# A change to a kernel

A Trainium2 kernel in Tile. Each change is traced through the code before it is run; then its result is given, and at the end why.

## The inputs

From the reference program:

~~~python
D_MODEL = 1024
BATCH = 1
SEQ = 512
DEPTH = 1
CHUNK = 64
CONV_CH = D_MODEL
CONV_WIDTH = 31
SG_WIDTH = D_MODEL
SG_HEADS = 8
SG_HEAD_DIM = SG_WIDTH // SG_HEADS
SG_BLOCK = 128
N_GROUPS = 4
EXPERTS_PER_GROUP = 8
N_EXPERTS = N_GROUPS * EXPERTS_PER_GROUP
TOP_K = 2
D_EXPERT = D_MODEL // 2
EXPERT_BLOCK = 256
IN_COLS = 2 * CONV_CH + 2 * SG_WIDTH + 2 * D_MODEL
EPS = 1e-6
N_HEADS_A = 8
HEAD_DIM_A = 64
N_IDX_HEADS = 16
IDX_DIM = 64
TOPK_MAX = 256
N_HEADS_B = 8
QK_NOPE_DIM = 64
QK_ROPE_DIM = 32
V_DIM_B = 64
Q_LORA = 384
KV_LORA = 256
D_MIX = N_HEADS_A * HEAD_DIM_A + N_HEADS_B * V_DIM_B
D_FF = 2816
ROPE_THETA = 10000.0
Q_BLOCK = 128
PROJ_SIZES = (
    N_HEADS_A * HEAD_DIM_A,
    HEAD_DIM_A,
    HEAD_DIM_A,
    N_IDX_HEADS * IDX_DIM,
    IDX_DIM,
    N_IDX_HEADS,
    Q_LORA,
    KV_LORA,
    QK_ROPE_DIM,
)
D_PROJ = sum(PROJ_SIZES)
_drawn_inputs = setup_inputs
def setup_inputs(seed=0):
    out = dict(first_inputs(seed))
    for name, value in second_inputs(seed + 1).items():
        if name != "x":
            out[name + "_2"] = value
    return out
def setup_inputs(seed=0):
    import zlib
    import numpy as np
    out = dict(_drawn_inputs(seed))
    spreads = {}
    factors = {'conv_ln_g': 2.897,
     'sg_ln_g': 3.708,
     'sg_ln_b': 3.307,
     'b_sg': 4.55,
     'b_router_group': 3.818,
     'b_router_expert': 4.312,
     'g_q_lat_2': 5.801,
     'g_kv_lat_2': 3.269,
     'g_ffn2_2': 3.158}
    for name, (base, spread) in spreads.items():
        noise = np.random.default_rng([zlib.crc32(name.encode()), seed]).standard_normal(out[name].shape)
        drawn = base * np.exp(spread * noise) if base else spread * noise
        out[name] = __import__('jax').numpy.asarray(drawn.astype(out[name].dtype))
    for name, factor in factors.items():
        out[name] = (out[name] * factor).astype(out[name].dtype)
    return out
~~~

## The kernel

This version passes the check below. Parts that the changes do not touch are left out, as marked.

~~~python
import math
from contextlib import ExitStack
import concourse.bass as bass
import concourse.tile as tile
from concourse import mybir
F32 = mybir.dt.float32
F32R = mybir.dt.float32r
I32 = mybir.dt.int32
AF = mybir.ActivationFunctionType
ALU = mybir.AluOpType
AX = mybir.AxisListType.X
DRAM = bass.MemoryType.DRAM
PSUM = bass.MemoryType.PSUM
T, D = 512, 1024
NT = T // 128
ND = D // 128
NE, NG, EG, DE = 32, 4, 8, 512
FF = 2816
NF = FF // 128
CW = 31
EPS = 1e-6
BIG = 1.0e30
TAKEN = -3.0e38
TOPK = 128
CONV_LATER = 2000
MOE_LOADS, MOE_FIRST = 16,20
NI, HA, HB = 16, 8, 8
IDX_SCALE = (NI * 64) ** -0.5
OOB = 1 << 20
VECS = [("norm_mix_g", 8), ("b_in", 48), ("conv_b", 8), ("conv_ln_g", 8), ("conv_ln_b", 8),
        ("b_conv_out", 8), ("b_sg_out", 8), ("b_out", 8), ("norm_ffn_g", 8), ("norm_final_g", 8),
        ("g_ffn1_2", 8), ("g_mix_2", 8), ("g_ffn2_2", 8), ("g_final_2", 8), ("g_q_lat_2", 3),
        ("g_kv_lat_2", 2), ("conv_w", 8 * CW)]
VOFF, _o = {}, 0
for _n, _w in VECS:
    VOFF[_n] = _o
    _o += _w
NV = _o
C_ID, C_U, C_IE, C_ID32, C_ID4, C_TOK, NC_ = 0, 128, 256, 288, 320, 324, 328
class Blocks:
    def __init__(self, tiles, n, w=512):
        self.tiles, self.n, self.w, self.per = tiles, n, w, 2048 // w
    def __getitem__(self, k):
        t, j = divmod(k, self.per)
        return self.tiles[t][:, j * self.w:(j + 1) * self.w]
class Stream:
    def __init__(self, net, items, loads, ahead):
        self.net, self.items, self.loads, self.ahead = net, items, loads, ahead
        self.raw, self.q, self.nl, self.ns, self.at = {}, [], 0, 0, 0
    def load(self, n):
        while self.nl < min(n, len(self.items)):
            key, fetch, _ = self.items[self.nl]
            if key not in self.raw:
                self.raw[key] = fetch()
            self.nl += 1
    def split(self, n):
        while self.ns < min(n, len(self.items)):
            self.load(self.ns + 1)
            key, _, view = self.items[self.ns]
            self.q.append(self.net.wtile(view(self.raw[key])))
            self.ns += 1
    def __next__(self):
        self.at += 1
        self.load(self.at + self.loads)
        self.split(self.at + self.ahead)
        return self.q.pop(0)
class Net:
    def __init__(self, tc, ctx, A, out):
        self.tc, self.nc, self.A, self.out, self.ctx = tc, tc.nc, A, out, ctx
        nc = self.nc
        ec = ctx.enter_context
        self.const = ec(tc.tile_pool(name="const", bufs=1))
        self.p8 = ec(tc.tile_pool(name="p8", bufs=16))
        self.p4 = ec(tc.tile_pool(name="p4", bufs=4))
        self.p2 = ec(tc.tile_pool(name="p2", bufs=5))
        self.wp = ec(tc.tile_pool(name="wp", bufs=3))
        self.sm = ec(tc.tile_pool(name="sm", bufs=2))
        self.pp = ec(tc.tile_pool(name="pp", bufs=8, space=PSUM))
        self.dr = ec(tc.tile_pool(name="dr", bufs=1, space=DRAM))
        c = self.const
        self.x = c.tile([128, ND, T], F32, name="x")
        for k in range(ND):
            nc.sync.dma_start(self.x[:, k, :], A["x"][:, k, :])
        self.vec = c.tile([128, NV], F32, name="vec")
        nc.scalar.dma_start(self.vec, A["vec"])
        self.cc = c.tile([128, NC_], F32, name="cc")
        nc.scalar.dma_start(self.cc, A["cc"])
        self.ident = self.cc[:, C_ID:C_ID + 128]
        self.ones = c.tile([128, 128], F32, name="ones")
        nc.vector.memset(self.ones, 1.0)
        self.table = self.dr.tile([T * NE, 4], I32, name="table")
        self.hrow = self.dr.tile([T, D], F32, name="hrow")
        self.yrow = self.dr.tile([2 * T, D], F32, name="yrow")
        self.pay = c.tile([128, NT, 2, 4], I32, name="pay")
    def v(self, name, k):
        o = VOFF[name] + k
        return self.vec[:, o:o + 1]
    def t8(self, shape, dt=F32):
        return self.p8.tile(shape, dt, name="t8", tag="t8")
    def t4(self, shape, dt=F32):
        return self.p4.tile(shape, dt, name="t4", tag="t4")
    def t2(self, n=512, dt=F32):
        return self.p2.tile([128, n], dt, name="t2", tag="t2")
    def s(self, name, shape, dt=F32, bufs=None):
        return self.sm.tile(shape, dt, name=name, tag=name, bufs=bufs)
    def keep(self, name, shape, dt=F32):
        return self.ph.tile(shape, dt, name=name, tag=name, bufs=1)
    def phase(self):
        return self.tc.tile_pool(name="ph", bufs=1)
    def ps(self):
        return self.pp.tile([128, 512], F32, name="ps", tag="ps")
    def blocks(self, n, dt=F32, w=512):
        return Blocks([self.t8([128, 2048], dt) for _ in range(-(-n * w // 2048))], n, w)
    def hilo(self, hi, lo, src):
        nc = self.nc
        nc.scalar.copy(hi, src)
        nc.vector.tensor_tensor(lo, src, hi.bitcast(F32), op=ALU.subtract)
    def wtile(self, view):
        shape = list(view.shape)
        wh = self.wp.tile(shape, F32R, name="wh", tag="wh")
        wl = self.wp.tile(shape, F32R, name="wl", tag="wl")
        self.hilo(wh, wl, view)
        return wh, wl
    def stream(self, items, loads=4, ahead=2):
        return Stream(self, items, loads, ahead)
    def load8(self, src):
        def f():
            r = self.t8(list(src.shape))
            self.nc.sync.dma_start(r, src)
            return r
        return f
    def load4(self, src):
        def f():
            r = self.t4(list(src.shape))
            self.nc.sync.dma_start(r, src)
            return r
        return f
    def stat_items(self, name, src, ncol):
        return [((name, m // 2), self.load8(src[m // 2]),
                 (lambda r, h=m % 2: r[:, :, h * 128:h * 128 + 128])) for m in ncol]
    def mm3(self, acc, a, b, first, last):
        mm = self.nc.tensor.matmul
        mm(acc, a[1], b[0], start=first, stop=False)
        mm(acc, a[0], b[1], start=False, stop=False)
        mm(acc, a[0], b[0], start=False, stop=last)
    def rsqrt(self, v, n, nm):
        nc = self.nc
        sq = self.s("rs", [128, 8])[:, :n]
        r0 = self.s("r0", [128, 8])[:, :n]
        t = self.s("rt", [128, 8])[:, :n]
        r = self.s(nm, [128, n])
        nc.scalar.activation(sq, v, AF.Sqrt)
        nc.vector.reciprocal(r0, sq)
        nc.vector.tensor_tensor(t, r0, r0, op=ALU.mult)
        nc.vector.tensor_tensor(t, t, v, op=ALU.mult)
        nc.vector.tensor_scalar(t, t, -0.5, 1.5, op0=ALU.mult, op1=ALU.add)
        nc.vector.tensor_tensor(r, r0, t, op=ALU.mult)
        return r
    def colsum(self, sq):
        p = self.ps()
        for i in range(NT):
            self.nc.tensor.matmul(p[:, 2 * i:2 * i + 2], sq[:, i * 128:i * 128 + 128],
                                  self.ones[:, 0:2], start=True, stop=True)
        return p[:, 0:8].rearrange("p (a b) -> p a b", b=2)[:, :, 0]
    def rows(self, r):
        p = self.ps()
        for i in range(NT):
            self.nc.tensor.matmul(p[:, i * 128:i * 128 + 128],
                                  r[:, i:i + 1].to_broadcast([128, 128]), self.ident,
                                  start=True, stop=True)
        return p
    def bcast(self, r, nm):
        o = self.keep(nm, [128, 512])
        self.nc.scalar.copy(o, self.rows(r))
        return o
    def sumsq(self, blocks, n, psum=False):
        nc = self.nc
        acc = self.t2()
        for k in range(n):
            if k == 0:
                nc.scalar.activation(acc, blocks(k), AF.Square)
            else:
                t = self.t2()
                nc.scalar.activation(t, blocks(k), AF.Square)
                nc.vector.tensor_tensor(acc, acc, t, op=ALU.add)
        return acc
    def rstd(self, acc, n, nm):
        nc = self.nc
        v = self.s("var", [128, NT])
        nc.vector.tensor_scalar(v, self.colsum(acc), 1.0 / n, EPS, op0=ALU.mult, op1=ALU.add)
        return self.rsqrt(v, NT, nm)
    def norm_first(self, gname):
        nc = self.nc
        acc = self.sumsq(lambda k: self.x[:, k, :], ND)
        rt = self.rstd(acc, D, "rtok")
        rbc = self.bcast(rt, "rbc")
        xh, xl = self.blocks(ND, F32R), self.blocks(ND, F32R)
        for k in range(ND):
            t = self.t2()
            nc.vector.scalar_tensor_tensor(t, self.x[:, k, :], self.v(gname, k), rbc,
                                           op0=ALU.mult, op1=ALU.mult)
            self.hilo(xh[k], xl[k], t)
        return xh, xl
    def norm(self, gname, keep=True):
        nc = self.nc
        acc = self.sumsq(lambda k: self.x[:, k, :], ND)
        xh, xl = self.blocks(ND, F32R), self.blocks(ND, F32R)
        for k in range(ND):
            g = self.v(gname, k)
            nc.scalar.mul(xh[k], self.x[:, k, :], g)
            nc.vector.scalar_tensor_tensor(xl[k], self.x[:, k, :], g, xh[k].bitcast(F32),
                                           op0=ALU.mult, op1=ALU.subtract)
        rt = self.rstd(acc, D, "rtok")
        return xh, xl, rt, self.bcast(rt, "rbc") if keep else self.rows(rt)
    def mixer(self):
        nc, A = self.nc, self.A
        mul, add, sub = ALU.mult, ALU.add, ALU.subtract
        xh, xl = self.norm_first("norm_mix_g")
        w1 = A["w_in"]
        order = list(range(16))
        items = self.stat_items("w1", w1, range(16))
        for c in range(8, 12):
            for h in range(2):
                items.append((("w1", c), self.load8(w1[c]),
                              (lambda r, h=h: r[:, 4 * h:4 * h + 4, :])))
        items += self.stat_items("w1", w1, range(24, 48))
        for nm in ("w_sg_out", "w_conv_out", "w_out"):
            items += self.stat_items(nm, A[nm], range(8))
        st = self.stream(items)
        def proj():
            wh, wl = next(st)
            acc = self.ps()
            for k in range(ND):
                self.mm3(acc, (wh[:, k], wl[:, k]), (xh[k], xl[k]), k == 0, k == ND - 1)
            return acc
        y = self.blocks(ND)
        for c in range(ND):
            a1 = proj()
            a2 = proj()
            if c % 3 == 0:
                gps = self.t8([128, 3, 544])
                nc.gpsimd.memset(gps[:, :, 0:32], 0.0)
            gp = gps[:, c % 3, :]
            t2 = self.t2()
            nc.scalar.activation(t2, a2, AF.Sigmoid, bias=self.v("b_in", 8 + c))
            nc.vector.scalar_tensor_tensor(gp[:, 32:544], a1, self.v("b_in", c), t2, op0=add, op1=mul)
            with self.tc.high_priority(offset=-CONV_LATER):
                for j in range(CW):
# ... lines 249 to 264 left out
        V = [v2[i // 2][:, i % 2, :] for i in range(NT)]
# ... lines 266 to 314 left out
        def proj2(rh, rl):
            wh, wl = next(st)
            acc = self.ps()
            for k in range(ND):
                self.mm3(acc, (wh[:, k], wl[:, k]), (rh[k], rl[k]), k == 0, k == ND - 1)
            return acc
        for m in range(ND):
            acc = proj2(sh, sl)
            nc.vector.scalar_tensor_tensor(gb[m], acc, self.v("b_sg_out", m), gb[m], op0=add, op1=mul)
        sm = self.t2()
        nc.vector.tensor_tensor(sm, y[0], y[1], op=add)
        for k in range(2, ND):
# ... lines 327 to 329 left out
        for k in range(ND):
            nc.vector.scalar_tensor_tensor(y[k], mean, -1.0 / D, y[k], op0=mul, op1=add)
        acc = self.sumsq(lambda k: y[k], ND)
        rc = self.bcast(self.rstd(acc, D, "rconv"), "rbc2")
        yh, yl = self.blocks(ND, F32R), self.blocks(ND, F32R)
        for k in range(ND):
            nc.vector.tensor_tensor(y[k], y[k], rc, op=mul)
            nc.scalar.activation(y[k], y[k], AF.Silu, bias=self.v("conv_ln_b", k), scale=self.v("conv_ln_g", k))
            self.hilo(yh[k], yl[k], y[k])
        mh, ml = self.blocks(ND, F32R), self.blocks(ND, F32R)
        for m in range(ND):
            acc = proj2(yh, yl)
# ... lines 342 to 350 left out
    def slots(self):
        nc = self.nc
        ini = self.t2(T * NE // 128 * 4, I32)
        ini4 = ini.rearrange("p (a c) -> p a c", c=4)
        nc.gpsimd.memset(ini4[:, :, 0:2], OOB)
        nc.gpsimd.memset(ini4[:, :, 2:4], 0)
        nc.gpsimd.dma_start(self.table.rearrange("(p a) c -> p (a c)", p=128), ini)
        tok = self.cc[:, C_TOK:C_TOK + NT].rearrange("p (i o) -> p i o", o=1)
        for j in range(2):
            nc.vector.tensor_copy(self.pay[:, :, j, 0:1], tok)
            nc.vector.tensor_scalar(self.pay[:, :, j, 1:2], tok, float(j * T), None, op0=ALU.add)
            nc.vector.memset(self.pay[:, :, j, 3:4], 0)
    def weights(self, e, ws):
        items = []
        gv, uv, dv = (w.rearrange("(k p) f -> p k f", p=128) for w in ws)
        for kq in range(4):
            for nm, src in (("g", gv), ("u", uv)):
                h = kq // 2
                items.append(((nm, e, h), self.load8(src[:, 4 * h:4 * h + 4, :]),
                              (lambda r, q=kq % 2: r[:, 2 * q:2 * q + 2, :])))
        for k in range(4):
            items.append((("d", e, k // 2), self.load8(dv[:, 2 * (k // 2):2 * (k // 2) + 2, :]),
                          (lambda r, q=k % 2: r[:, q:q + 1, :])))
        return items[0:8], items[8:12]
    def moe_stream(self):
        A = self.A
        self.W3 = (A["w_gate"], A["w_up"], A["w_down"])
        wi = [self.weights(e, [w[e] for w in self.W3]) for e in range(NE)]
        items = list(wi[0][0])
        for e in range(NE):
            items += (wi[e + 1][0] if e + 1 < NE else []) + wi[e][1]
        self.mst = self.stream(items, loads=MOE_LOADS)
        self.mst.load(MOE_FIRST)
    def moe(self):
        nc, A, tc = self.nc, self.A, self.tc
        mul, add, sub = ALU.mult, ALU.add, ALU.subtract
        wr = self.keep("wr", [128, ND, NG + NE])
        nc.gpsimd.dma_start(wr, A["w_router"])
        br = self.keep("br", [128, NG + NE])
        nc.gpsimd.dma_start(br, A["b_router"].partition_broadcast(128))
        W = NG + NE
        lg = [self.ps() for _ in range(NT)]
        hT = self.blocks(ND)
        acc = self.t2()
        for k in range(ND):
            nc.scalar.mul(hT[k], self.x[:, k, :], self.v("norm_ffn_g", k))
            t = acc if k == 0 else self.t2()
            nc.scalar.activation(t, self.x[:, k, :], AF.Square)
            if k:
                nc.vector.tensor_tensor(acc, acc, t, op=add)
            for i in range(NT):
                nc.tensor.matmul(lg[i][:, 0:W], hT[k][:, i * 128:i * 128 + 128], wr[:, k, :],
                                 start=k == 0, stop=k == ND - 1)
        rt = self.rstd(acc, D, "rtok")
        L = self.keep("lg", [128, NT, W])
        for i in range(NT):
            nc.vector.scalar_tensor_tensor(L[:, i, :], lg[i][:, 0:W], rt[:, i:i + 1], br, op0=mul, op1=add)
        hrow, yrow, table, pay = self.hrow, self.yrow, self.table, self.pay
        for i in range(NT):
            ht = self.t4([128, D])
            for h in range(2):
                p = self.ps()
                for k in range(4):
                    nc.tensor.transpose(p[:, k * 128:k * 128 + 128],
                                        hT[4 * h + k][:, i * 128:i * 128 + 128], self.ident)
                nc.scalar.mul(ht[:, h * 512:h * 512 + 512], p, rt[:, i:i + 1])
            nc.scalar.dma_start(hrow[i * 128:i * 128 + 128, :], ht)
        def small(nm, w, dt=F32):
            return self.keep(nm, [128, NT, w], dt)
        def col(off, w):
            return self.cc[:, off:off + w].rearrange("p (o w) -> p o w", o=1).to_broadcast([128, NT, w])
        def bc(t, w):
            return t.to_broadcast([128, NT, w])
        def red(nm, src, op):
            o = small(nm, 1)
            nc.vector.tensor_reduce(o, src, axis=AX, op=op)
            return o
        def first(nm, src, mx, w, desc):
            e = small(nm, w)
            nc.vector.tensor_tensor(e, src, bc(mx, w), op=ALU.is_equal)
            nc.vector.tensor_tensor(e, e, col(desc, w), op=mul)
            m = red(nm + "m", e, ALU.max)
            nc.vector.tensor_tensor(e, e, bc(m, w), op=ALU.is_equal)
            return e
        G, E = L[:, :, 0:NG], L[:, :, NG:W]
        gm = red("gm", G, ALU.max)
        go = first("go", G, gm, NG, C_ID4)
        gx = small("gx", NG)
        nc.vector.tensor_tensor(gx, G, bc(gm, NG), op=sub)
        nc.scalar.activation(gx, gx, AF.Exp)
        gs = red("gs", gx, ALU.add)
        gw = small("gw", 1)
        nc.vector.reciprocal(gw, gs)
        nc.vector.tensor_scalar(go, go, -1.0, BIG, op0=add, op1=mul)
        Em = small("Em", NE)
        E4 = E.rearrange("p i (g e) -> p i g e", e=EG)
        M4 = Em.rearrange("p i (g e) -> p i g e", e=EG)
        g4 = go.rearrange("p i (g o) -> p i g o", o=1)
        for i in range(NT):
            nc.vector.tensor_tensor(M4[:, i], E4[:, i], g4[:, i].to_broadcast([128, NG, EG]), op=add)
        m1 = red("m1", Em, ALU.max)
        o1 = first("o1", Em, m1, NE, C_ID32)
        nc.vector.scalar_tensor_tensor(Em, o1, -2.0 * BIG, Em, op0=mul, op1=add)
        m2 = red("m2", Em, ALU.max)
        o2 = first("o2", Em, m2, NE, C_ID32)
        d = small("d", 1)
        nc.vector.tensor_tensor(d, m2, m1, op=sub)
        nc.scalar.activation(d, d, AF.Exp)
        ds = small("ds", 1)
        nc.vector.tensor_scalar(ds, d, 1.0, None, op0=add)
        nc.vector.reciprocal(ds, ds)
        nc.vector.tensor_tensor(ds, ds, gw, op=mul)
        O = small("O", NE)
        nc.vector.tensor_tensor(O, o1, o2, op=add)
        P = small("P", NE)
        nc.vector.memset(P[:, 0, :], 0.0)
# ... lines 467 to 469 left out
        fl = "p i e -> p (i e)"
        nc.tensor.matmul(rk[:, 0:128], self.cc[:, C_U:C_U + 128], O.rearrange(fl), start=True, stop=False)
        nc.tensor.matmul(rk[:, 0:128], self.ones, P.rearrange(fl), start=False, stop=True)
        row = small("row", NE)
        nc.vector.scalar_tensor_tensor(row, rk[:, 0:128].rearrange("p (i e) -> p i e", e=NE), float(NE),
                                       col(C_IE, NE), op0=mul, op1=add)
        payf = pay.bitcast(F32)
        dest = self.keep("dest", [128, NT, 2], I32)
        tmp = small("tmp", NE)
        for j, o in enumerate((o1, o2)):
            nc.vector.tensor_tensor(tmp, row, o, op=mul)
            rr = red("rr%d" % j, tmp, ALU.add)
# ... lines 482 to 484 left out
        NR = T * NE
        prev = []
        for i in range(NT):
            for j in range(2):
                ins = nc.gpsimd.indirect_dma_start(
                    table, bass.IndirectOffsetOnAxis(ap=dest[:, i, j:j + 1], axis=0),
                    pay[:, i, j, :], None, bounds_check=NR - 1, oob_is_err=False)
                for q in prev:
                    tc.declare_no_dep(ins.ins, q.ins, reason="distinct rows")
                prev.append(ins)
        cn = self.ps()
        nc.tensor.matmul(cn[:, 0:NE], self.ones, O[:, NT - 1, :], start=True, stop=False)
        nc.tensor.matmul(cn[:, 0:NE], self.ones, P[:, NT - 1, :], start=False, stop=True)
        cm = self.keep("cm", [128, 4])
        nc.vector.tensor_reduce(cm[:, 0:1], cn[:, 0:NE], axis=AX, op=ALU.max)
        nc.vector.tensor_scalar(cm[:, 1:2], cm[:, 0:1], 128.5, 1.0, op0=ALU.is_gt, op1=add)
        for q in (256.5, 384.5):
            nc.vector.tensor_scalar(cm[:, 2:3], cm[:, 0:1], q, None, op0=ALU.is_gt)
            nc.vector.tensor_tensor(cm[:, 1:2], cm[:, 1:2], cm[:, 2:3], op=add)
        rounds = self.keep("rounds", [128, 1], I32)
        tab = self.keep("tab", [128, NE, 4], I32)
        trow = table.rearrange("(r e) c -> r (e c)", e=NE)
        nc.gpsimd.dma_start(tab.rearrange("p e c -> p (e c)"), trow[0:128, :])
        xts = [self.t8([128, D]) for b in range(2)]
        for b in range(2):
            nc.gpsimd.memset(xts[b], 0.0)
        st = self.mst
        a = self.expert_up(st, xts[0], tab[:, 0, :], hrow)
        for e in range(NE):
            aT = self.expert_tr(a)
            if e + 1 < NE:
                a = self.expert_up(st, xts[(e + 1) % 2], tab[:, e + 1, :], hrow)
            self.expert_down(st, aT, tab[:, e, :], yrow)
        tc.keep_in_program_order(nc.vector.tensor_copy(rounds, cm[:, 1:2]))
        nr = nc.values_load(rounds[0:1, 0:1], min_val=1, max_val=NT)
        with tc.For_i(1, nr, 1) as b:
            with tc.For_i(0, NE, 1) as e:
                tb = self.keep("tabx", [128, 4], I32)
                nc.sync.dma_start(tb, trow[bass.ds(b * 128, 128), bass.ds(e * 4, 4)])
                ws = [w[bass.ds(e, 1)].rearrange("o k f -> (o k) f") for w in self.W3]
                st = self.stream(sum(self.weights(0, ws), []))
                aT = self.expert_tr(self.expert_up(st, xts[0], tb, hrow))
                self.expert_down(st, aT, tb, yrow)
        for i in range(NT):
            ya, yb = self.t4([128, D]), self.t4([128, D])
            nc.sync.dma_start(ya, yrow[i * 128:i * 128 + 128, :])
            nc.scalar.dma_start(yb, yrow[T + i * 128:T + i * 128 + 128, :])
            nc.vector.tensor_tensor(ya, ya, yb, op=add)
            for h in range(2):
                p = self.ps()
                for k in range(4):
                    nc.tensor.transpose(p[:, k * 128:k * 128 + 128],
                                        ya[:, (4 * h + k) * 128:(4 * h + k) * 128 + 128], self.ident)
                xs = self.x[:, 4 * h:4 * h + 4, i * 128:i * 128 + 128]
                nc.vector.tensor_tensor(xs, xs, p.rearrange("p (k t) -> p k t", t=128), op=add)
    def expert_up(self, st, xt, tab, hrow):
        nc = self.nc
        nc.gpsimd.indirect_dma_start(xt, None, hrow, bass.IndirectOffsetOnAxis(ap=tab[:, 0:1], axis=0),
                                     bounds_check=T - 1, oob_is_err=False)
        xT = self.t8([128, 2, D], F32R)
        for h in range(2):
            p = self.ps()
            for k in range(4):
                nc.tensor.transpose(p[:, k * 128:k * 128 + 128],
                                    xt[:, (4 * h + k) * 128:(4 * h + k) * 128 + 128], self.ident)
            hs = slice(h * 512, h * 512 + 512)
            self.hilo(xT[:, 0, hs], xT[:, 1, hs], p)
        pg, pu = self.ps(), self.ps()
        for kq in range(4):
            gw, uw = next(st), next(st)
            for acc, (wh, wl) in ((pg, gw), (pu, uw)):
                for q in range(2):
                    k = 2 * kq + q
                    ks = slice(k * 128, k * 128 + 128)
                    self.mm3(acc, (xT[:, 0, ks], xT[:, 1, ks]), (wh[:, q], wl[:, q]), k == 0, k == ND - 1)
        sg = self.t2()
        nc.scalar.activation(sg, pg, AF.Silu)
        a = self.t2()
        nc.vector.tensor_tensor(a, pu, sg, op=ALU.mult)
        return a
    def expert_tr(self, a):
        nc = self.nc
        p = self.ps()
        for k in range(4):
            nc.tensor.transpose(p[:, k * 128:k * 128 + 128], a[:, k * 128:k * 128 + 128], self.ident)
        aT = self.t4([128, 2, 512], F32R)
        self.hilo(aT[:, 0], aT[:, 1], p)
        return aT
    def expert_down(self, st, aT, tab, yrow):
        nc = self.nc
        tf = tab.bitcast(F32)
        py = [self.ps(), self.ps()]
        for k in range(4):
            wh, wl = next(st)
            ks = slice(k * 128, k * 128 + 128)
            for h in range(2):
                hs = slice(h * 512, h * 512 + 512)
                self.mm3(py[h], (aT[:, 0, ks], aT[:, 1, ks]), (wh[:, 0, hs], wl[:, 0, hs]), k == 0, k == 3)
        y = self.t4([128, D])
        for h in range(2):
            nc.scalar.mul(y[:, h * 512:h * 512 + 512], py[h], tf[:, 2:3])
        nc.gpsimd.indirect_dma_start(yrow, bass.IndirectOffsetOnAxis(ap=tab[:, 1:2], axis=0), y, None,
                                     bounds_check=2 * T - 1, oob_is_err=False)
    def final1(self):
        nc = self.nc
        acc = self.sumsq(lambda k: self.x[:, k, :], ND)
        rbc = self.bcast(self.rstd(acc, D, "rtok"), "rbc")
        for k in range(ND):
            xk = self.x[:, k, :]
            nc.vector.scalar_tensor_tensor(xk, xk, self.v("norm_final_g", k), rbc,
                                           op0=ALU.mult, op1=ALU.mult)
    def ffn(self, gname, wg, wu, wd):
        nc = self.nc
        mul, add, sub = ALU.mult, ALU.add, ALU.subtract
        xh, xl, rt, rbc = self.norm(gname)
        items = []
        for m in range(NF):
            for nm, w in (("g", wg), ("u", wu)):
                items.append(((nm, m), self.load4(w[m]), (lambda r: r)))
        st = self.stream(items)
        ab = []
        for m in range(NF):
            accs = []
            for j in range(2):
                wh, wl = next(st)
                acc = self.ps()
                for k in range(ND):
                    self.mm3(acc, (wh[:, k], wl[:, k]), (xh[k], xl[k]), k == 0, k == ND - 1)
                accs.append(acc)
            if m % 2 == 0:
                ab.append(self.t8([128, 2, 2, 512], F32R))
            t = self.t2()
            nc.vector.tensor_tensor(t, accs[0], rbc, op=mul)
            nc.scalar.activation(t, t, AF.Silu)
            a = self.t2()
            nc.vector.tensor_tensor(a, accs[1], rbc, op=mul)
            nc.vector.tensor_tensor(a, a, t, op=mul)
            self.hilo(ab[m // 2][:, 0, m % 2], ab[m // 2][:, 1, m % 2], a)
        KC = [(0, 8), (8, 8), (16, 6)]
        items = [(("d", m2, j), self.load8(wd[m2][:, k0:k0 + n, :]),
                  (lambda r, h=h: r[:, :, h * 128:h * 128 + 128]))
                 for m2 in range(4) for j, (k0, n) in enumerate(KC) for h in range(2)]
        st = self.stream(items)
        for m2 in range(4):
            accs = [self.ps(), self.ps()]
            for k0, n in KC:
                for h in range(2):
                    wh, wl = next(st)
                    for k in range(n):
                        kk = k0 + k
                        t = ab[kk // 2]
                        self.mm3(accs[h], (wh[:, k], wl[:, k]), (t[:, 0, kk % 2], t[:, 1, kk % 2]),
                                 kk == 0, kk == NF - 1)
            for h in range(2):
                xm = self.x[:, 2 * m2 + h, :]
                nc.vector.scalar_tensor_tensor(xm, accs[h], 0.5, xm, op0=mul, op1=add)
    def rope_rows(self, acc, tab, n):
        nc = self.nc
        a, b = self.t2(), self.t2()
        nc.vector.tensor_tensor(a[0:n], acc[0:n], tab[0:n], op=ALU.mult)
        nc.vector.tensor_tensor(b[0:n], acc[n:2 * n], tab[n:2 * n], op=ALU.mult)
        return a, b
    def attention(self):
        nc, A = self.nc, self.A
        mul, add, sub = ALU.mult, ALU.add, ALU.subtract
        xh, xl, rt, rbc = self.norm("g_mix_2", keep=False)
        ct = self.t8([128, 4, 512])
        nc.scalar.dma_start(ct[:, 0:3], A["ct"])
        cb = self.keep("cb", [128, 512])
        nc.scalar.dma_start(cb, A["cb"])
        t3 = self.keep("t3", [128, NT, 96])
        nc.scalar.dma_start(t3, A["t3"])
        ktab, qtab, krt, rkb = (ct[:, j] for j in range(4))
        nc.vector.tensor_tensor(ktab, ktab, rbc, op=mul)
        nc.vector.tensor_tensor(krt, krt, rbc, op=mul)
        for i in range(NT):
            nc.vector.tensor_scalar(t3[:, i, :], t3[:, i, :], rt[:, i:i + 1], None, op0=mul)
        wf, wqi, wqa = A["w_f"], A["w_qi"], A["w_qa"]
        def tok_items(nm, w, c):
            return [((nm, c), self.load8(w[c]), (lambda r, h=h: r[:, 4 * h:4 * h + 4, :])) for h in range(2)]
        items = self.stat_items("wf", wf, [0])
        for c in range(4):
            items += tok_items("qi", wqi, c)
        items += self.stat_items("wf", wf, range(1, 8))
        for c in range(2):
            items += tok_items("qa", wqa, c)
        st = self.stream(items)
        def proj():
            wh, wl = next(st)
            acc = self.ps()
            for k in range(ND):
                self.mm3(acc, (wh[:, k], wl[:, k]), (xh[k], xl[k]), k == 0, k == ND - 1)
            return acc
        def key(acc):
            a, b = self.rope_rows(acc, ktab, 64)
            r = self.t2()
            nc.vector.tensor_tensor(r[0:64], a[0:64], b[0:64], op=add)
            nc.vector.tensor_tensor(r[64:128], a[0:64], b[0:64], op=add)
            k = self.t4([128, 2, 512], F32R)
            self.hilo(k[:, 0], k[:, 1], r)
            return k
        def queries(w, tiles, n):
            accs = {i: self.ps() for i in tiles}
            for h in range(2):
                wh, wl = next(st)
                for i in tiles:
                    tk = slice(i * 128, i * 128 + 128)
                    for k in range(4):
                        kk = 4 * h + k
                        self.mm3(accs[i][:, 0:n], (xh[kk][:, tk], xl[kk][:, tk]), (wh[:, k], wl[:, k]),
                                 kk == 0, kk == ND - 1)
            m = len(tiles)
# ... lines 697 to 702 left out
                def tab(o):
                    return t3[:, i, 32 * o:32 * o + 32].rearrange("p (o d) -> p o d", o=1)
# ... lines 705 to 741 left out
        acc = proj()
# ... lines 743 to 751 left out
        nc.scalar.copy(Va.rearrange("p i d -> p (i d)"), tp[:, 0:NT * 64])
        def latent(n, gname):
            lh, ll = self.blocks(n, F32R), self.blocks(n, F32R)
            ss = self.t2()
# ... lines 756 to 775 left out
        nc.vector.tensor_tensor(qtab, qtab, self.rows(rq), op=mul)
# ... lines 777 to 789 left out
        items = []
# ... lines 791 to 796 left out
        def mix_tile(j):
            t = self.t8([128, 2, 2, 512], F32R)
            for q in range(2):
                mh[j + q], ml[j + q] = t[:, 0, q], t[:, 1, q]
# ... lines 801 to 823 left out
            def score(p, i):
                tk = slice(i * 128, i * 128 + 128)
                e = 128 * (i + 1)
                self.mm3(p, (qk[0:96, 0, tk], qk[0:96, 1, tk]), (qk[0:96, 2, 0:e], qk[0:96, 3, 0:e]), True, True)
# ... lines 828 to 842 left out
        def dsa_head(h):
            r = slice(64 * (h % 2), 64 * (h % 2) + 64)
            c = h // 2
            q = qa[c // 2]
            def score(p, i):
                tk = slice(i * 128, i * 128 + 128)
                e = 128 * (i + 1)
                self.mm3(p, (q[r, 0, c % 2, tk], q[r, 1, c % 2, tk]), (ka[r, 0, 0:e], ka[r, 1, 0:e]), True, True)
            return score, lambda s: Va[:, s, :]
        self.heads(dsa_head, lambda i: cb[:, 384:512] if i == 0 else sc[:, i - 1, 0:128 * (i + 1)],
                   64 ** -0.5, lambda c: mh[c], lambda c: ml[c])
        st = self.stream(self.stat_items("wo2", A["w_o2"], range(8)))
# ... lines 855 to 862 left out
    PO = [0, 128, 384, 768]
    SO = [0, 512, 896, 1152]
    def head_scores(self, score, bias, scale):
# ... lines 866 to 868 left out
        P = self.t8([128, 1280])
# ... lines 870 to 873 left out
        def part(i):
            return P[:, self.PO[i]:self.PO[i] + 128 * (i + 1)]
# ... lines 876 to 902 left out
    def pair_values(self, PT, V, oh, ol):
        acc = self.ps()
        for s in range(NT):
            for h in range(2):
                self.nc.tensor.matmul(acc[64 * h:64 * h + 64, s * 128:512], V[h](s),
                                      PT[h][:, self.SO[s]:self.SO[s] + 512 - s * 128],
                                      start=s == 0, stop=s == NT - 1, skip_group_check=True)
        self.hilo(oh, ol, acc)
    def heads(self, make, bias, scale, oh, ol, lag=2):
        P, V = {}, {}
        for h in range(8 + lag):
            if h < 8:
                score, V[h] = make(h)
                P[h] = self.head_scores(score, bias, scale)
            g = h - lag
            if g >= 0:
                self.head_transpose(P[g])
                if g % 2 == 1:
                    self.pair_values([P[g - 1], P[g]], [V[g - 1], V[g]], oh(g // 2), ol(g // 2))
    def finish(self):
        nc = self.nc
        acc = self.sumsq(lambda k: self.x[:, k, :], ND)
        rbc = self.bcast(self.rstd(acc, D, "rtok"), "rbc")
        for k in range(ND):
            o = self.t2()
            nc.vector.scalar_tensor_tensor(o, self.x[:, k, :], self.v("g_final_2", k), rbc,
                                           op0=ALU.mult, op1=ALU.mult)
            nc.sync.dma_start(self.out[k * 128:k * 128 + 128, :], o)
    def dump(self):
        for k in range(ND):
            self.nc.sync.dma_start(self.out[k * 128:k * 128 + 128, :], self.x[:, k, :])
def layout(inputs):
# ... lines 935 to 937 left out
    def chunks(w, n):
        K, M = w.shape
        return np.ascontiguousarray(w.reshape(K // 128, 128, M // n, n).transpose(2, 1, 0, 3))
    def cols(v):
        return v.reshape(-1, 128).T
    A = {}
    A["x"] = np.ascontiguousarray(g["x"].T.reshape(ND, 128, T).transpose(1, 0, 2))
    vec = [(g[n].reshape(CW, ND, 128).transpose(2, 1, 0).reshape(128, -1) if n == "conv_w" else cols(g[n]))
           for n, _ in VECS]
    A["vec"] = np.ascontiguousarray(np.concatenate(vec, axis=1))
    cc = np.zeros((128, NC_), np.float32)
    cc[:, C_ID:C_ID + 128] = np.eye(128, dtype=np.float32)
# ... lines 950 to 952 left out
    cc[:, C_ID4:C_ID4 + 4] = 4 - np.arange(4, dtype=np.float32)
    cc[:, C_TOK:C_TOK + 4] = np.arange(128, dtype=np.float32)[:, None] + 128 * np.arange(4, dtype=np.float32)
    A["cc"] = cc
    w = g["w_in"]
    a1, a2, u, v, gl = w[:, 0:1024], w[:, 1024:2048], w[:, 2048:3072], w[:, 3072:4096], w[:, 4096:]
    a = np.stack([a1.reshape(D, 8, 128), a2.reshape(D, 8, 128)], axis=2).reshape(D, 2048)
    A["w_in"] = chunks(np.concatenate([a, v, u, gl], axis=1), 256)
    A["b_v"] = np.ascontiguousarray(g["b_in"][3072:4096])
# ... lines 961 to 963 left out
    for n in ("w_conv_out", "w_sg_out", "w_out"):
        A[n] = chunks(g[n], 256)
    wr = np.concatenate([g["w_router_group"], g["w_router_expert"]], axis=1)
    A["w_router"] = np.ascontiguousarray(wr.reshape(ND, 128, NG + NE).transpose(1, 0, 2))
    A["b_router"] = np.concatenate([g["b_router_group"], g["b_router_expert"]])
    A["w_gate"], A["w_up"], A["w_down"] = (np.ascontiguousarray(g["w_expert_" + n]) for n in ("gate", "up", "down"))
# ... lines 970 to 975 left out
    def swap(m):
        h = m.shape[1] // 2
        return np.concatenate([m[:, h:], m[:, :h]], axis=1)
# ... lines 979 to 987 left out
    A["w_uv"] = chunks(ukv[:, :, 64:128].reshape(256, 512), 512)[0]
    A["w_o2"] = chunks(g["w_out_2"], 256)
    pos = np.arange(T, dtype=np.float32)
    def rope(dim):
        inv = np.float32(10000.0) ** (-np.arange(0, dim, 2, dtype=np.float32) / np.float32(dim))
        ang = pos[:, None] * inv[None, :]
        return np.cos(ang), np.sin(ang)
    c, s = rope(64)
    cb_, sb_ = rope(32)
    one = np.ones((64, T), np.float32)
    ct = [np.concatenate([c.T, c.T, -s.T, s.T]), np.concatenate([one, cb_.T, cb_.T, -sb_.T, sb_.T]),
          np.concatenate([cb_.T, cb_.T, -sb_.T, sb_.T, one])]
    A["ct"] = np.ascontiguousarray(np.stack(ct, axis=1), dtype=np.float32)
    t3 = np.concatenate([c, -s, s], axis=1)
    A["t3"] = np.ascontiguousarray(t3.reshape(NT, 128, 96).transpose(1, 0, 2))
    cb = np.zeros((128, 512), np.float32)
    cb[:, 384:] = np.where(np.arange(128)[None, :] > np.arange(128)[:, None], np.float32(-BIG), np.float32(0))
    A["cb"] = cb
    return A
def program(tc, ctx, A, out):
    n = Net(tc, ctx, A, out)
    for f in (n.mixer, n.moe, n.final1,
              lambda: n.ffn("g_ffn1_2", A["w1_gate"], A["w1_up"], A["w1_down"]),
              n.attention,
              lambda: n.ffn("g_ffn2_2", A["w2_gate"], A["w2_up"], A["w2_down"]),
              n.finish):
        with n.phase() as n.ph:
            f()
def kernel(**inputs):
    import numpy as np
    import concourse.bacc as bacc
    from concourse.bass_utils import run_bass_kernel_spmd
    nc = bacc.Bacc("TRN2", target_bir_lowering=False, num_devices=1)
    arrays = {"in_" + k: v for k, v in layout(inputs).items()}
    A = {k[3:]: nc.dram_tensor(k, v.shape, mybir.dt.from_np(v.dtype), kind="ExternalInput").ap()
         for k, v in arrays.items()}
    out = nc.dram_tensor("out_0", (D, T), F32, kind="ExternalOutput").ap()
    with tile.TileContext(nc) as tc, ExitStack() as ctx:
        program(tc, ctx, A, out)
    r = run_bass_kernel_spmd(nc, [arrays], core_ids=[0])
    return np.ascontiguousarray(r.results[0]["out_0"].T)[None]
~~~

## The check

Each version is built for the chip and then run in the instruction-level simulator with its race detector on. The run must end, and the outputs must be finite and agree with the reference within bounds. A version can fail by a data race, a semaphore race, a deadlock, NaN or inf, wrong values, a read of memory that it has not written, or a refusal by the build. The simulator fills memory that was never written with NaN and refuses most reads of bytes that still belong to an earlier tile. Tile gives a tile its slot at its first write; tiles of one tag take their slots in the order in which the code first writes them, while other ready work may be reordered; a deadlock over slots is found when the kernel is built.

## Change 1, to the kernel above

~~~diff
--- before.py
+++ after.py
@@ -23,7 +23,8 @@
 TAKEN = -3.0e38
 TOPK = 128
 CONV_LATER = 2000
-MOE_LOADS, MOE_FIRST = 16,20
+FFN_FIRST = 3
+MOE_LOADS, MOE_FIRST = 12, 16
 NI, HA, HB = 16, 8, 8
 IDX_SCALE = (NI * 64) ** -0.5
 OOB = 1 << 20
@@ -92,6 +93,9 @@
         self.hrow = self.dr.tile([T, D], F32, name="hrow")
         self.yrow = self.dr.tile([2 * T, D], F32, name="yrow")
         self.pay = c.tile([128, NT, 2, 4], I32, name="pay")
+        self.g12 = c.tile([128, ND], F32, name="g12")
+        o1, o2 = VOFF["norm_final_g"], VOFF["g_ffn1_2"]
+        nc.vector.tensor_tensor(self.g12, self.vec[:, o1:o1 + ND], self.vec[:, o2:o2 + ND], op=ALU.mult)
     def v(self, name, k):
         o = VOFF[name] + k
         return self.vec[:, o:o + 1]
@@ -173,15 +177,13 @@
         o = self.keep(nm, [128, 512])
         self.nc.scalar.copy(o, self.rows(r))
         return o
-    def sumsq(self, blocks, n, psum=False):
+    def sumsq(self, blocks, n, scale=lambda k: 1.0):
         nc = self.nc
         acc = self.t2()
         for k in range(n):
-            if k == 0:
-                nc.scalar.activation(acc, blocks(k), AF.Square)
-            else:
-                t = self.t2()
-                nc.scalar.activation(t, blocks(k), AF.Square)
+            t = self.t2() if k else acc
+            nc.scalar.activation(t, blocks(k), AF.Square, scale=scale(k))
+            if k:
                 nc.vector.tensor_tensor(acc, acc, t, op=ALU.add)
         return acc
     def rstd(self, acc, n, nm):
@@ -384,7 +386,7 @@
     def moe(self):
         nc, A, tc = self.nc, self.A, self.tc
         mul, add, sub = ALU.mult, ALU.add, ALU.subtract
-        wr = self.keep("wr", [128, ND, NG + NE])
+        wr = self.t2(ND * (NG + NE)).rearrange("p (k w) -> p k w", k=ND)
         nc.gpsimd.dma_start(wr, A["w_router"])
         br = self.keep("br", [128, NG + NE])
         nc.gpsimd.dma_start(br, A["b_router"].partition_broadcast(128))
@@ -515,6 +517,8 @@
             if e + 1 < NE:
                 a = self.expert_up(st, xts[(e + 1) % 2], tab[:, e + 1, :], hrow)
             self.expert_down(st, aT, tab[:, e, :], yrow)
+        self.fst = self.ffn_stream(A["w1_gate"], A["w1_up"], A["w1_down"])
+        self.fst.load(FFN_FIRST)
         tc.keep_in_program_order(nc.vector.tensor_copy(rounds, cm[:, 1:2]))
         nr = nc.values_load(rounds[0:1, 0:1], min_val=1, max_val=NT)
         with tc.For_i(1, nr, 1) as b:
@@ -525,16 +529,16 @@
                 st = self.stream(sum(self.weights(0, ws), []))
                 aT = self.expert_tr(self.expert_up(st, xts[0], tb, hrow))
                 self.expert_down(st, aT, tb, yrow)
-        for i in range(NT):
-            ya, yb = self.t4([128, D]), self.t4([128, D])
-            nc.sync.dma_start(ya, yrow[i * 128:i * 128 + 128, :])
-            nc.scalar.dma_start(yb, yrow[T + i * 128:T + i * 128 + 128, :])
-            nc.vector.tensor_tensor(ya, ya, yb, op=add)
+        yv = yrow.rearrange("(j i p) d -> i p j d", j=2, p=128)
+        for i in range(NT):
+            ya = self.t8([128, 2, D])
+            (nc.sync if i % 2 == 0 else nc.scalar).dma_start(ya, yv[i])
+            nc.vector.tensor_tensor(ya[:, 0], ya[:, 0], ya[:, 1], op=add)
             for h in range(2):
                 p = self.ps()
                 for k in range(4):
                     nc.tensor.transpose(p[:, k * 128:k * 128 + 128],
-                                        ya[:, (4 * h + k) * 128:(4 * h + k) * 128 + 128], self.ident)
+                                        ya[:, 0, (4 * h + k) * 128:(4 * h + k) * 128 + 128], self.ident)
                 xs = self.x[:, 4 * h:4 * h + 4, i * 128:i * 128 + 128]
                 nc.vector.tensor_tensor(xs, xs, p.rearrange("p (k t) -> p k t", t=128), op=add)
     def expert_up(self, st, xt, tab, hrow):
@@ -585,23 +589,45 @@
             nc.scalar.mul(y[:, h * 512:h * 512 + 512], py[h], tf[:, 2:3])
         nc.gpsimd.indirect_dma_start(yrow, bass.IndirectOffsetOnAxis(ap=tab[:, 1:2], axis=0), y, None,
                                      bounds_check=2 * T - 1, oob_is_err=False)
-    def final1(self):
-        nc = self.nc
-        acc = self.sumsq(lambda k: self.x[:, k, :], ND)
-        rbc = self.bcast(self.rstd(acc, D, "rtok"), "rbc")
+    def norm2(self):
+        nc = self.nc
+        mul, add = ALU.mult, ALU.add
+        xh, xl = self.blocks(ND, F32R), self.blocks(ND, F32R)
+        for k in range(ND):
+            g = self.g12[:, k:k + 1]
+            nc.scalar.mul(xh[k], self.x[:, k, :], g)
+            nc.vector.scalar_tensor_tensor(xl[k], self.x[:, k, :], g, xh[k].bitcast(F32),
+                                           op0=mul, op1=ALU.subtract)
+        a1 = self.sumsq(lambda k: self.x[:, k, :], ND)
+        a2 = self.sumsq(lambda k: self.x[:, k, :], ND, lambda k: self.v("norm_final_g", k))
+        r1 = self.rstd(a1, D, "rtok")
+        v = self.s("var2", [128, NT])
+        nc.vector.tensor_scalar(v, self.colsum(a2), 1.0 / D, None, op0=mul)
+        nc.vector.tensor_tensor(v, v, r1, op=mul)
+        nc.vector.tensor_tensor(v, v, r1, op=mul)
+        nc.vector.tensor_scalar(v, v, EPS, None, op0=add)
+        r2 = self.rsqrt(v, NT, "rtok2")
+        nc.vector.tensor_tensor(r2, r2, r1, op=mul)
+        rbc = self.bcast(r2, "rbc")
+        b1 = self.rows(r1)
         for k in range(ND):
             xk = self.x[:, k, :]
-            nc.vector.scalar_tensor_tensor(xk, xk, self.v("norm_final_g", k), rbc,
-                                           op0=ALU.mult, op1=ALU.mult)
-    def ffn(self, gname, wg, wu, wd):
-        nc = self.nc
-        mul, add, sub = ALU.mult, ALU.add, ALU.subtract
-        xh, xl, rt, rbc = self.norm(gname)
+            nc.vector.scalar_tensor_tensor(xk, xk, self.v("norm_final_g", k), b1, op0=mul, op1=mul)
+        return xh, xl, None, rbc
+    KC = [(0, 8), (8, 8), (16, 6)]
+    def ffn_stream(self, wg, wu, wd):
         items = []
         for m in range(NF):
             for nm, w in (("g", wg), ("u", wu)):
                 items.append(((nm, m), self.load4(w[m]), (lambda r: r)))
-        st = self.stream(items)
+        items += [(("d", m2, j), self.load8(wd[m2][:, k0:k0 + n, :]),
+                   (lambda r, h=h: r[:, :, h * 128:h * 128 + 128]))
+                  for m2 in range(4) for j, (k0, n) in enumerate(self.KC) for h in range(2)]
+        return self.stream(items)
+    def ffn(self, st, normed):
+        nc = self.nc
+        mul, add, sub = ALU.mult, ALU.add, ALU.subtract
+        xh, xl, rt, rbc = normed()
         ab = []
         for m in range(NF):
             accs = []
@@ -620,14 +646,9 @@
             nc.vector.tensor_tensor(a, accs[1], rbc, op=mul)
             nc.vector.tensor_tensor(a, a, t, op=mul)
             self.hilo(ab[m // 2][:, 0, m % 2], ab[m // 2][:, 1, m % 2], a)
-        KC = [(0, 8), (8, 8), (16, 6)]
-        items = [(("d", m2, j), self.load8(wd[m2][:, k0:k0 + n, :]),
-                  (lambda r, h=h: r[:, :, h * 128:h * 128 + 128]))
-                 for m2 in range(4) for j, (k0, n) in enumerate(KC) for h in range(2)]
-        st = self.stream(items)
         for m2 in range(4):
             accs = [self.ps(), self.ps()]
-            for k0, n in KC:
+            for k0, n in self.KC:
                 for h in range(2):
                     wh, wl = next(st)
                     for k in range(n):
@@ -1006,11 +1027,9 @@
     return A
 def program(tc, ctx, A, out):
     n = Net(tc, ctx, A, out)
-    for f in (n.mixer, n.moe, n.final1,
-              lambda: n.ffn("g_ffn1_2", A["w1_gate"], A["w1_up"], A["w1_down"]),
-              n.attention,
-              lambda: n.ffn("g_ffn2_2", A["w2_gate"], A["w2_up"], A["w2_down"]),
-              n.finish):
+    def ffn2():
+        n.ffn(n.ffn_stream(A["w2_gate"], A["w2_up"], A["w2_down"]), lambda: n.norm("g_ffn2_2"))
+    for f in (n.mixer, n.moe, lambda: n.ffn(n.fst, n.norm2), n.attention, ffn2, n.finish):
         with n.phase() as n.ph:
             f()
 def kernel(**inputs):
~~~

### Trace

1. The diff, hunk by hunk.
- Constants: `FFN_FIRST = 3`; `MOE_LOADS, MOE_FIRST` go from 16, 20 to 12, 16 (tag t8 lookahead).
- `__init__`: const tile `g12` [128, 8], the product of two `vec` slices.
- `sumsq`: `psum` dropped, `scale=scale(k)` added.
- `moe`: `wr` moves from `keep` to tag t2.
- `moe`: `self.fst` is built and three items are loaded (tag t4) before the `For_i` nest.
- `moe` tail: one t8 tile `ya` [128, 2, D] per i replaces two t4 tiles.
- `final1` becomes `norm2`; `ffn_stream` joins the gate, up and down items; `ffn(st, normed)`.
- Local `KC` and the second stream are removed.
- `program`: six phases.

2. `g12`. Two [128, 8] slices of `vec`, both from partition 0, SBUF fp32, on VectorE. The writer is `nc.scalar.dma_start(self.vec, A["vec"])`, earlier in `__init__`. It costs 32 bytes per partition. `wr` takes 8·36·4 = 1152 bytes out of `ph`, and it fits a 2048-byte t2 slot. Space does not grow materially.

3. `sumsq`. An activation computes func(scale·in + bias), so `a2` holds (g·x)². `self.v(...)` is a [128, 1] SBUF pointer, a legal scale. The printed callers pass two or three positional arguments. Any caller in `latent` is left out.

4. `wr` in t2 (5 slots). Write order: `wr`, `acc`, then `t` for k = 1..7. `wr` lives until the k = 7 matmuls and `acc` until `colsum`. Each `t` is released by its own add, so three slots rotate: t1, t2, t3, then t4 waits only on t1's add. The source `A["w_router"]` is [128, 8, 36], matching the view. Mixer tiles of this tag end inside the mixer. This closes.

5. MoE lookahead. `load(self.at + self.loads)` now holds fewer raw t8 tiles than before. The calls to `moe_stream` and `slots` are in left-out mixer lines.

6. Tag t4 around the loop. The pool is `p4`, bufs=4, and its largest tiles are 4096 bytes: `aT` [128, 2, 512], `y` [128, 1024], `w[m]`. `self.fst.load(3)` fetches items 0, 1, 2: ("g",0), ("u",0), ("g",1), each through `load4`. Their only readers are the `hilo` calls in `wtile`, reached through `next(st)` in `ffn`, after the loop. So three of four slots are held across the loop. Before the loop, these loads wait for earlier `aT`/`y` tiles. At e = 31, `aT31` and `y31` were written earlier in tag order. The third load needs `aT31` released, which the down matmuls do without help from later code. That part resolves.

7. Can the loop body run in one slot? The body runs `aT = self.expert_tr(...)`, whose `self.t4([128, 2, 512], F32R)` takes slot four at the `hilo` write. `expert_down` reads `aT[:, 0, ks]`, `aT[:, 1, ks]` in the matmuls for k = 0..3, into `py[0]`, `py[1]`. Then `y = self.t4([128, D])` is first written by `nc.scalar.mul(y[...], py[h], tf[:, 2:3])`. The slot is given at that write, and `aT`'s last reader is the k = 3, h = 1 matmul. Do those matmuls depend on `y`? They need `wp` tiles (wh/wl, 3 slots each), t8 raws and two PSUM banks, none tied to `y`. So `aT` is released, and `y` takes the same slot. Next trip: `aT` waits for the indirect store of `y`, which needs only `y` and `tb`. One slot suffices, serially. The size 4096 given in step 6 needs checking: 2·512·4 = 4096 and 1024·4 = 4096, both per partition; `w[m]` [128, 8, 128] is also 4096. It agrees.

8. Tag t8 in the loop. The `fst` prefetch touches no t8. The body holds `xts[0]`, `xT` and at most six raws (g, u, d, two each), against 16 slots.

9. MoE tail. The old `ya`, `yb` would have needed two t4 slots at once; the change moves them to t8. `yv[i]` under "(j i p) d -> i p j d" gives row j·512 + i·128 + p: i = 0, j = 1 is rows 512..639, and i = 3, j = 1 is rows 896..1023. These match `T + i*128`. The tile is 2·1024·4 = 8192 bytes, equal to a [128, 2048] tile. The step lies on the DRAM side, and the SBUF side has partitions in dim 0. Tile orders the read after the `yrow` scatters through the tile's history.

10. `norm2` arithmetic. The old path: x' = x·g1·r1, then `norm` gave x'·g2 and r2 = rsqrt(mean(x'²) + EPS). mean(x'²) = r1²·mean((g1·x)²), which is `v` after two multiplies by `r1`. The matmul input is x·g12, scaled afterwards by `rbc` = r1·r2. That is the same product. `x` is overwritten by `xk·g1·b1` last in program order, after the reads for `xh`, `xl`, `a1`, `a2`, so Tile's write-after-read edges hold. `b1` is PSUM, the single PSUM tensor input of that instruction, read by VectorE only.

11. `norm2` slots. t2: `a1` and `a2` live together plus rotating `t`: three needed of five. sm tags: `rs`, `r0`, `rt` have two slots and are used twice; `rtok`, `rtok2`, `var2` are separate. `colsum` and `rows` take four short-lived banks of eight. `keep("rbc")` is in this phase's `ph`. All fit.

12. `ffn` t4. First `next`: at = 1, `load(5)` writes items 3 and 4. Item 3 takes the free slot. Item 4 waits for item 0's `hilo`, which `split(3)` issues and which needs only `wp` slots. The steady state is that of four slots with splits two ahead, each release independent of later loads.

13. `ffn` t8 with the merged stream. Items 0..43 are gate/up; 44 onward are down, two items per key. `load(at+4)` first reaches index 44 at at = 41 (m = 20, j = 0). Live then: `xh`, `xl` (4 tiles), `ab` 0..9 (10 tiles), so d(0,0) is tile 15. `ab[10]` is written after at = 42: tile 16. At at = 43, `load(47)` reaches index 46, d(0,1): tile 17. What frees a slot? d(0,0) is split at at = 43 (item 44) and at = 44 (item 45). Item 44's `wtile` needs the `wh` slot of item 41, freed by m = 20 matmuls; item 45 needs item 42's, freed by m = 21, j = 0 matmuls, which need item 42's split and `xh`. None needs d(0,1). `xh`/`xl` also free after item 43's matmuls. At at = 45, d(0,2) finds those four slots. The waiting DMA is the last on the sync queue, behind all t4 loads. No cycle. Are other t8 tiles live? `xts` and `ya` end in `moe`.

14. Down indexing is unchanged: order m2, j, h matches `for k0, n in self.KC: for h`. The last item is index 67, at = 68; `kk` ends at 21. The removed `final1` phase had no semaphores of its own. `ffn2` follows the same counts as step 13.

15. Weighing. No printed line shows a certain fault. The riskiest new access is the three t4 tiles held across the dynamic loop, leaving one slot for `aT` and `y`. It is closed by `y` being first written in `nc.scalar.mul(y[...], py[h], ...)`, after every reader of `aT`. How the builder releases a slot inside `For_i` the Trainium skill does not say; a slot deadlock there is the main remaining risk, the full t8 pool at m = 21 the second. The forecast is a pass.

Verdict before the run: it passes the check (chance of passing: 66 in 100).

### Result

The version deadlocked.

~~~text
DeadlockException: Deadlock detected!
Tile t4_9170 (needed by I-9015, BassTileLoopBlock from kernel.py::524) is waiting for a slot of tag 't4' (without tag= or offset=, a tile's tag is its name) of pool 'p4' (bufs=4); only 3 of that tag's slots are held (by t4_8994, t4_8996, t4_8998), but this control-flow block can't start until as many are free as its body uses.
If the tiles on a line above must be live at the same time, raise bufs= for their tag or give some of them another tag.
  line 1044, in kernel: with tile.TileContext(nc) as tc, ExitStack() as ctx:
~~~

## Trying a fix

The message says that the loop block I-9015 cannot start: t4_9170 has no slot in `p4` (bufs=4), while t4_8994, t4_8996 and t4_8998 hold three. Those three match `self.fst.load(FFN_FIRST)`: with `FFN_FIRST = 3`, `load4` fetches ("g",0), ("u",0) and ("g",1) before `tc.For_i(1, nr, 1)`. Their readers, the `hilo` calls of `wtile`, come only in `ffn`, after the loop. The body writes two t4 tiles, `aT` and `y`. Step 7 let them share one slot in turn, but the block must find its slots free before it starts: 3 + 2 exceeds 4. The change's prefetch set this off. A repair can leave two slots at the loop's entry. Lowering the count to 2 does so and keeps the early prefetch; moving the load below the loop would lose it, and a fifth slot would cost 4096 bytes per partition.

~~~diff
--- before.py
+++ after.py
@@ -24,5 +24,5 @@
 TOPK = 128
 CONV_LATER = 2000
-FFN_FIRST = 3
+FFN_FIRST = 2
 MOE_LOADS, MOE_FIRST = 12, 16
 NI, HA, HB = 16, 8, 8
~~~

Two prefetched tiles and the body's two make four, so the block can start whether or not `aT` and `y` overlap. In `ffn`, the first `load(5)` then fetches items 2, 3 and 4; two find free slots and item 4 waits for item 0's `hilo`, which needs no later load. No space is added. The remaining risk is a fault the build had not reached, in `norm2` or in the full t8 pool at m = 21; both recount as closing. Chance of passing: 88 in 100.

The patched version passed the check.

The run confirms that two held tiles leave the loop block the slots that it needs, and that the build meets no further fault; the patched version was not run on a chip. The patch cures the fault for the check. It gives up one early load, ("g",1), which `ffn` now fetches after the loop. `bufs=5` for `p4` is another place to mend, if 4096 bytes per partition are free.

## Why change 1 failed

The deciding rule comes from the message: a control-flow block "can't start until as many are free as its body uses". A slot that is released only by work scheduled after the block therefore cannot help the block to start. That `y` could follow `aT` in one slot did not let this block start with one slot free; the two runs, refused with one free slot and accepted with two, show that its body counts for two. A count of tiles alone is not the rule either: the body writes twelve `wh` tiles to a tag of three slots, and the kernel builds.

`aT` and `y` stand in the kernel before the change too. They were protected there because no printed t4 tile was held across the loop for a later reader. With `FFN_FIRST = 2` there is no slot to spare.

On a chip. The build stops while the instructions are being ordered, so no program exists and nothing reaches a chip.

The trace in hindsight. Step 6 counted correctly: three of four slots are held across the loop. Step 7 went wrong with "One slot suffices, serially." It applied the straight-line rule, slot at first write and release after the last reader, inside a `For_i` body, and did not ask how many slots the block must find free before it starts. The printed code gave both numbers: two `self.t4(` calls in the body, one free slot. Step 15 named a slot deadlock there as the main remaining risk, yet called it closed by the `nc.scalar.mul(y[...], py[h], ...)` line; that closure is false.

The second risk, the full t8 pool of step 13, stands unchanged in the patched version and was not a fault. Step 8's count also holds under the entry rule: seven t8 tiles of the body (`xT` and six raws) plus `xts[0]`, which is held from before the loop, against 16 slots.

To carry over. When tiles stay held across a control-flow block, as a prefetch that is read only after a `For_i` does, subtract them from the tag's `bufs` and compare the remainder with the slots of that tag that the body uses, here two for `aT` and `y`.
